# A change to a kernel

A Trainium2 kernel in Tile for eight cores. Each change is traced through the code before it is run; then its result is given, and at the end why.

## The inputs

From the reference program:

~~~python
D_MODEL = 1024
BATCH = 1
SEQ = 1024
DEPTH = 1
CHUNK = 64
N_META = 16
D_MIX = D_MODEL
EPS = 1e-6
CONV_CH = D_MIX // 2
CONV_GROUPS = 8
CONV_K_MIX = 3
GDN_HEADS = 4
GDN_HEAD_DIM = 128
GDN_W = GDN_HEADS * GDN_HEAD_DIM
CONV_K_QKV = 4
GDN_CHUNK = CHUNK
PROJ_COLS = 3 * CONV_CH + 3 * GDN_W + GDN_W + 2 * GDN_HEADS
SPLIT_AT = [CONV_CH, 2 * CONV_CH, 3 * CONV_CH, 3 * CONV_CH + 3 * GDN_W,
            3 * CONV_CH + 4 * GDN_W, 3 * CONV_CH + 4 * GDN_W + GDN_HEADS]
N_GROUPS = 4
EXPERTS_PER_GROUP = 8
N_EXPERTS = N_GROUPS * EXPERTS_PER_GROUP
TOP_K = 2
D_EXPERT = D_MODEL // 2
EXPERT_BLOCK = 128
kernel_name = "hymba_conv_gdn_hmoe_layer"
_drawn_inputs = setup_float32
def setup_float32(seed: int = 0) -> dict:
    key = jax.random.key(0)
    ks = jax.random.split(key, 24)
    f32 = jnp.float32
    nrm = lambda k, shape, scale: jax.random.normal(k, shape, f32) * scale
    gain = lambda k, shape: 1.0 + 0.02 * jax.random.normal(k, shape, f32)
    dt = jnp.exp(jax.random.uniform(ks[8], (DEPTH, GDN_HEADS), f32,
                                    math.log(1e-3), math.log(1e-1)))
    dt_bias = dt + jnp.log(-jnp.expm1(-dt))
    a_log = jnp.log(jax.random.uniform(ks[7], (DEPTH, GDN_HEADS), f32, 1.0, 16.0))
    return {
        'x': jax.random.normal(ks[0], (BATCH, SEQ, D_MODEL), f32),
        'meta_tokens': nrm(ks[1], (N_META, D_MODEL), 1.0),
        'mix_norm_w': gain(ks[2], (DEPTH, D_MODEL)),
        'w_in': nrm(ks[3], (DEPTH, D_MODEL, PROJ_COLS), D_MODEL ** -0.5),
        'conv_mix_w': nrm(ks[4], (DEPTH, CONV_K_MIX, CONV_CH), CONV_K_MIX ** -0.5),
        'conv_mix_norm_w': gain(ks[5], (DEPTH, CONV_CH)),
        'qkv_conv_w': nrm(ks[6], (DEPTH, CONV_K_QKV, 3 * GDN_W), CONV_K_QKV ** -0.5),
        'a_log': a_log,
        'dt_bias': dt_bias,
        'gdn_norm_w': gain(ks[9], (DEPTH, GDN_HEAD_DIM)),
        'w_out': nrm(ks[10], (DEPTH, D_MIX, D_MODEL), D_MIX ** -0.5),
        'ffn_norm_w': gain(ks[11], (DEPTH, D_MODEL)),
        'w_group': nrm(ks[12], (DEPTH, D_MODEL, N_GROUPS), D_MODEL ** -0.5),
        'b_group': nrm(ks[13], (DEPTH, N_GROUPS), 0.01),
        'w_router': nrm(ks[14], (DEPTH, D_MODEL, N_GROUPS, EXPERTS_PER_GROUP), D_MODEL ** -0.5),
        'b_router': nrm(ks[15], (DEPTH, N_GROUPS, EXPERTS_PER_GROUP), 0.01),
        'w_gate': nrm(ks[16], (DEPTH, N_EXPERTS, D_MODEL, D_EXPERT), D_MODEL ** -0.5),
        'w_up': nrm(ks[17], (DEPTH, N_EXPERTS, D_MODEL, D_EXPERT), D_MODEL ** -0.5),
        'w_down': nrm(ks[18], (DEPTH, N_EXPERTS, D_EXPERT, D_MODEL), D_EXPERT ** -0.5),
        'final_norm_w': gain(ks[19], (D_MODEL,)),
    }
def setup_float32(seed=0):
    import zlib
    import numpy as np
    out = dict(_drawn_inputs(seed))
    spreads = {}
    factors = {'conv_mix_norm_w': 8.118,
     'gdn_norm_w': 12.555,
     'b_group': 33.129,
     'b_router': 25.236,
     'final_norm_w': 8.064,
     'ffn_norm_w': 4.712}
    for name, (base, spread) in spreads.items():
        noise = np.random.default_rng([zlib.crc32(name.encode()), seed]).standard_normal(out[name].shape)
        drawn = base * np.exp(spread * noise) if base else spread * noise
        out[name] = jnp.asarray(drawn.astype(out[name].dtype))
    for name, factor in factors.items():
        out[name] = (out[name] * factor).astype(out[name].dtype)
    return out
def setup_inputs():
    return {k: jnp.asarray(v).astype(jnp.bfloat16) for k, v in setup_float32(0).items()}
~~~

## The kernel

This version passes the check below. Parts that the changes do not touch are left out, as marked.

~~~python
import contextlib
import math
import numpy as np
import ml_dtypes
import concourse.bass as bass
from concourse import mybir
from concourse.kernels.custom_comms.mesh import (
    tile_mesh_allgather_device,
    tile_mesh_alltoall_device,
)
F32 = mybir.dt.float32
BF16 = mybir.dt.bfloat16
F16 = mybir.dt.float16
U32 = mybir.dt.uint32
AF = mybir.ActivationFunctionType
ALU = mybir.AluOpType
AX = mybir.AxisListType
P = 128
NH = 16
PADC = 3
NT = PADC + NH + P
NK = NH + P
KD = 8
EPS = 1e-6
GROUPS = [list(range(8))]
LEVELS = [1, 2, 4, 8, 16, 32, 64]
F32_TABLES = ("tri", "ones", "tri5", "blk16", "strict", "strict5", "blk")
def input_shard_spec():
    return {}
def _tables():
    j = np.arange(P)[:, None]
    i = np.arange(P)[None, :]
# ... lines 33 to 58 left out
    idb = (j == i).astype(ml_dtypes.bfloat16)
# ... lines 60 to 62 left out
    return np.ascontiguousarray(f32), np.ascontiguousarray(masks), np.ascontiguousarray(m16), idb, m01
def kernel(tc, ins, outs):
    _build(tc, ins, outs, None)
def _build(tc, ins, outs, dbg):
# ... lines 67 to 69 left out
    V, S, G, T, SY = nc.vector, nc.scalar, nc.gpsimd, nc.tensor, nc.sync
# ... lines 71 to 76 left out
    xn2_all = nc.dram_tensor("xn2_all", [1024, 1024], BF16)
    ysend = [nc.dram_tensor(f"ysend{n}", [1024, 512], BF16) for n in range(2)]
    pid = SY.partition_id()
    x = ins["x"][0]
    w_in = ins["w_in"][0].rearrange("(k p) n -> p k n", p=P)
    w_out = ins["w_out"][0].rearrange("(k p) n -> p k n", p=P)
    with tc.sbuf_pool(name="c", bufs=1) as cp, tc.sbuf_pool(name="w", bufs=1) as wp, \
            tc.psum_pool(name="pa", bufs=1) as pp, tc.psum_pool(name="pacc", bufs=1) as pacc:
        ph = contextlib.ExitStack()
        sp = ph.enter_context(tc.sbuf_pool(name="s", bufs=1))
        def ps(shape, dt=F32, tag="p"):
            return pp.tile(shape, dt, name="p" + tag, tag=tag, bufs={"p": 4, "f": 2}[tag])
        def acc(shape, n):
            return pacc.tile(shape, F32, name=f"hacc{n}")
        def wchunk(shape, src, after=None):
            t = wp.tile(shape, BF16, name="wk", tag="w", bufs=12)
            if after is not None:
                V.tensor_copy(t[0:1, 0, 0:1], after)
            SY.dma_start(out=t[:], in_=src)
            return t
        def acc(shape, n):
            return pacc.tile(shape, F32, name=f"hacc{n}")
        order = tc.manual_schedule()
        order.__enter__()
        LNEXP = "natural_log_exp_and_others"
        S.preload_act_table_set(LNEXP)
        xm = cp.tile([P, 1024], BF16, name="xm")
        SY.dma_start(out=xm[:], in_=x[bass.ds(pid * 128, 128), :])
        hx = sp.tile([32, 1024], BF16, name="hx", tag="k0")
        SY.dma_start(out=hx[0:NH], in_=x[bass.ds((pid * 128 + 1008) % 1024, NH), :])
        m01 = cp.tile([P, 2], F32, name="m01")
        SY.dma_start(out=m01[:], in_=c_m01[bass.ds(pid, 1), :].rearrange("o t -> (o t)").partition_broadcast(P))
        wbc = sp.tile([P, 1024], BF16, name="wbc", tag="k3")
        S.dma_start(out=wbc[:], in_=ins["mix_norm_w"][0, :].partition_broadcast(P))
        cf = cp.tile([P, t_f32.shape[1]], F32, name="cf")
        S.dma_start(out=hx[16:32], in_=ins["meta_tokens"][:, :])
        S.dma_start(out=cf[:], in_=c_f32[:, :])
        cm = cp.tile([P, t_mk.shape[1]], F32, name="cm")
        wab = cp.tile([P, KD, 8], BF16, name="wab")
        G.dma_start(out=wab[:], in_=w_in[:, :, 3584:3592])
        wrows = sp.tile([72, P], BF16, name="wrows")
        G.dma_start(out=wrows[0:48, :], in_=ins["qkv_conv_w"][0].rearrange("j (t p) -> (j t) p", p=P))
        idb = cp.tile([P, P], BF16, name="idb")
        G.dma_start(out=idb[:], in_=c_idb[:, :])
        abw = sp.tile([P, 2, 5], BF16, name="abw")
        V.memset(abw[:], 0.0)
        G.dma_start(out=abw[:, 0, 0:4], in_=ins["a_log"][0, :].partition_broadcast(P))
        G.dma_start(out=abw[:, 1, 0:4], in_=ins["dt_bias"][0, :].partition_broadcast(P))
        G.dma_start(out=wrows[48:60, :], in_=ins["conv_mix_w"][0].rearrange("j (t p) -> (j t) p", p=P))
        G.dma_start(out=wrows[60:64, :], in_=ins["conv_mix_norm_w"][0].rearrange("(t p) -> t p", p=P))
        G.dma_start(out=wrows[64:72, :], in_=ins["ffn_norm_w"][0].rearrange("(t p) -> t p", p=P))
        wc = {}
        mf = cp.tile([P, t_f16.shape[1]], F16, name="mf")
        for nm, c0 in (("k", 2048), ("q", 1536), ("v", 2560), ("z", 3072), ("gc", 512), ("u", 1024), ("gb", 0)):
# ... lines 131 to 136 left out
        gnw = cp.tile([P, P], BF16, name="gnw")
        SY.dma_start(out=gnw[:], in_=ins["gdn_norm_w"][0, :].partition_broadcast(P))
        wr = sp.tile([P, KD, 36], BF16, name="wr")
        SY.dma_start(out=wr[:, :, 0:4], in_=ins["w_group"][0].rearrange("(k p) n -> p k n", p=P))
        SY.dma_start(out=wr[:, :, 4:36], in_=ins["w_router"][0].rearrange("(k p) g e -> p k (g e)", p=P))
        rb = sp.tile([P, 36], BF16, name="rb")
        SY.dma_start(out=rb[:, 0:4], in_=ins["b_group"][0, :].partition_broadcast(P))
        SY.dma_start(out=rb[:, 4:36], in_=ins["b_router"][0].rearrange("g e -> (g e)").partition_broadcast(P))
        fbc = cp.tile([P, 1024], BF16, name="fbc")
        SY.dma_start(out=fbc[:], in_=ins["ffn_norm_w"][0, :].partition_broadcast(P))
        lbc = cp.tile([P, 1024], BF16, name="lbc")
        SY.dma_start(out=lbc[:], in_=ins["final_norm_w"][:].partition_broadcast(P))
        zt = sp.tile([P, 512], BF16, name="zt", tag="ya")
        V.memset(zt[:], 0.0)
        for n in range(2):
            SY.dma_start(out=ysend[n][:, :].rearrange("(r p) f -> p r f", p=P), in_=zt[:].unsqueeze(1).to_broadcast([P, 8, 512]))
        ew = [[None] * 3 for _ in range(4)]
        def load_expert(g, i, after=None):
            src = ins[("w_gate", "w_up", "w_down")[i]][0][bass.ds(pid + 8 * g, 1)].rearrange("o (k p) n -> p (o k) n", p=P)
            ew[g][i] = wchunk([P, 4, 1024] if i == 2 else [P, KD, 512], src, after)
        for i in range(3):
# ... lines 158 to 170 left out
        def rms_scale(src, n, width, name, jp=None, halves=1):
            jp = jp or sp
            junk = jp.tile([P, width], BF16, name="junk", tag="junk")
            ss = cp.tile([P, halves], F32, name=name + "ss")
            hw = width // halves
            for q in range(halves):
                S.activation(junk[:n, q * hw:(q + 1) * hw], src[:, q * hw:(q + 1) * hw], AF.Square, accum_out=ss[:n, q:q + 1])
            if halves == 2:
                G.tensor_tensor(out=ss[:n, 0:1], in0=ss[:n, 0:1], in1=ss[:n, 1:2], op=ALU.add)
            r = cp.tile([P, 1], F32, name=name + "r")
            G.tensor_scalar(out=r[:n], in0=ss[:n, 0:1], scalar1=1.0 / width, scalar2=EPS, op0=ALU.mult, op1=ALU.add)
            G.tensor_tensor(out=r[:n], in0=r[:n], in1=MH[:n], op=ALU.pow)
            return r
        xn = sp.tile([P, 1024], F32, name="xn", tag="f0")
        hn = sp.tile([32, 1024], F32, name="hn", tag="f1")
        xhi = sp.tile([P, KD, NT], BF16, name="xhi", tag="xhi")
        xlo = sp.tile([P, KD, NT], BF16, name="xlo", tag="xlo")
# ... lines 188 to 194 left out
        V.scalar_tensor_tensor(out=hn[:], in0=hx[:], scalar=rh[0:32], in1=wbc[0:32], op0=ALU.mult, op1=ALU.mult)
# ... lines 196 to 201 left out
        pt = ps([P, KD, 32])
        for k in range(KD):
            T.transpose(pt[:, k, :], hn[:, k * 128:(k + 1) * 128], ident[0:32, 0:32])
        hsel = sp.tile([P, KD, NH], F32, name="hsel")
        V.tensor_scalar(out=hsel[:], in0=pt[:, :, 0:NH], scalar1=m01[:, 0:1], scalar2=None, op0=ALU.mult)
        V.scalar_tensor_tensor(out=hsel[:], in0=pt[:, :, NH:], scalar=m01[:, 1:2], in1=hsel[:], op0=ALU.mult, op1=ALU.add)
        S.copy(xhi[:, :, PADC:PADC + NH], hsel[:])
        V.tensor_tensor(out=xlo[:, :, PADC:PADC + NH], in0=hsel[:], in1=xhi[:, :, PADC:PADC + NH], op=ALU.subtract)
        dbg("xhi", xhi[:])
        def proj_cm(pslice, wt, ct, t0, n, k0=0, k1=KD):
            for k in range(k0, k1):
                for s, src in enumerate((xhi, xlo)):
                    T.matmul(pslice, lhsT=wt[:, k, ct * 128:(ct + 1) * 128], rhs=src[:, k, t0:t0 + n],
                             start=(k == 0 and s == 0), stop=(k == KD - 1 and s == 1))
        def proj_tm(pslice, t0, rhs, k0=0, k1=KD):
            n = pslice.shape[0]
            for k in range(k0, k1):
                for s, src in enumerate((xhi, xlo)):
                    T.matmul(pslice, lhsT=src[:, k, t0:t0 + n], rhs=rhs(k), start=(k == 0 and s == 0), stop=(k == KD - 1 and s == 1))
        ab = sp.tile([P, 2, 5], F32, name="ab")
# ... lines 222 to 227 left out
        ah = sp.tile([NH, 8], F32, name="ah")
# ... lines 229 to 231 left out
        s5 = sp.tile([64, 2, 4], F32, name="s5")
        V.tensor_tensor(out=s5[:], in0=pa5[:].rearrange("p (s h) -> p s h", s=2), in1=sel[0:64].unsqueeze(1).to_broadcast([64, 2, 4]), op=ALU.mult)
        V.tensor_reduce(out=ab[0:64, :, 4:5], in_=s5[:], axis=AX.X, op=ALU.add)
        s5b = sp.tile([64, 2, 4], F32, name="s5b")
        V.tensor_tensor(out=s5b[:], in0=abw[0:64, :, 0:4], in1=sel[0:64].unsqueeze(1).to_broadcast([64, 2, 4]), op=ALU.mult)
        w5 = sp.tile([P, 2, 5], F32, name="w5")
        V.tensor_copy(w5[:], abw[:])
        V.tensor_reduce(out=w5[0:64, :, 4:5], in_=s5b[:], axis=AX.X, op=ALU.add)
        ptw = ps([P, 72], BF16, "f")
        T.transpose(ptw[:], wrows[:], idb[0:72, 0:72])
        wv = sp.tile([P, 72], F32, name="wv")
        V.tensor_copy(wv[:], ptw[:])
        qkv = sp.tile([P, 12, NK], F32, name="qkv", tag="b")
        cacc = sp.tile([P, 12, NK], F32, name="cacc", tag="a")
        conv_ps = {}
        def conv_mm(b):
            conv_ps[b] = pj = ps([P, 3, NT])
            for i in range(3):
                t = 3 * b + i
                proj_cm(pj[:, i, :], wc["kqv"[t // 4]], t % 4, 0, NT)
        def conv_ew(b):
            pj = conv_ps[b]
            info = [(i, t, (t + 4 if t < 4 else t - 4 if t < 8 else t), NH if 4 <= t < 8 else 0) for i, t in enumerate(range(3 * b, 3 * b + 3))]
            for i, t, wt, lo in info:
                S.activation(cacc[:, t, lo:], pj[:, i, lo:NK], AF.Copy, scale=wv[:, wt:wt + 1])
            for j in range(1, 4):
                for i, t, wt, lo in info:
                    V.scalar_tensor_tensor(out=cacc[:, t, lo:], in0=pj[:, i, j + lo:j + NK], scalar=wv[:, j * 12 + wt:j * 12 + wt + 1],
                                           in1=cacc[:, t, lo:], op0=ALU.mult, op1=ALU.add)
        conv_mm(0)
        y8 = sp.tile([P, 5], F32, name="y8")
        V.tensor_tensor(out=y8[:], in0=ab[:, 0, :], in1=w5[:, 1, :], op=ALU.add)
        t8 = sp.tile([P, 5], F32, name="t8")
        V.scalar_tensor_tensor(out=t8[:], in0=y8[:], scalar=-1.0, in1=y8[:], op0=ALU.mult, op1=ALU.min)
        S.activation(t8[:], t8[:], AF.Exp)
        S.activation(t8[:], t8[:], AF.Ln, bias=col(0))
        ea = sp.tile([P, 5], F32, name="ea")
        S.activation(ea[:], w5[:, 0, :], AF.Exp)
        be = sp.tile([P, 5], F32, name="be")
        S.activation(be[:], ab[:, 1, :], AF.Exp, scale=-1.0)
        V.scalar_tensor_tensor(out=t8[:], in0=y8[:], scalar=0.0, in1=t8[:], op0=ALU.max, op1=ALU.add)
        gg = sp.tile([P, 5], F32, name="gg")
        V.scalar_tensor_tensor(out=gg[:], in0=t8[:], scalar=-1.0, in1=ea[:], op0=ALU.mult, op1=ALU.mult)
        V.tensor_scalar(out=gg[:, 4:5], in0=gg[:, 4:5], scalar1=LT64, scalar2=None, op0=ALU.mult)
        V.tensor_scalar(out=be[:], in0=be[:], scalar1=1.0, scalar2=None, op0=ALU.add)
        V.reciprocal(be[:], be[:])
        gcol = sp.tile([P, 2, 5, P], F32, name="gcol", tag="f1")
# ... lines 279 to 287 left out
        gc = sp.tile([P, 2, 5], F32, name="gc")
        V.tensor_copy(gc[:], pg[:])
        eg = sp.tile([P, 5], F32, name="eg")
        S.activation(eg[:], gc[:, 0], AF.Exp)
        ekd = sp.tile([P, 5], F32, name="ekd")
        V.tensor_tensor(out=ekd[:], in0=gc[:, 1], in1=gc[:, 0], op=ALU.subtract)
        V.tensor_scalar(out=ekd[:], in0=ekd[:], scalar1=0.0, scalar2=None, op0=ALU.min)
        S.activation(ekd[:], ekd[:], AF.Exp)
        al = sp.tile([P, 5], F32, name="al")
        S.activation(al[:], gc[:, 1], AF.Exp)
        bg = sp.tile([P, 5], F32, name="bg")
        G.tensor_tensor(out=bg[:], in0=be[:], in1=eg[:], op=ALU.mult)
        ekm = sp.tile([64, 4], F32, name="ekm")
        G.tensor_scalar(out=ekm[:], in0=sel[0:64], scalar1=ekd[0:64, 4:5], scalar2=None, op0=ALU.mult)
# ... lines 302 to 306 left out
        E = sp.tile([P, 5, P], F32, name="E", tag="k0")
        for h in range(4):
            V.tensor_scalar(out=E[:, h, :], in0=pG[:, h, :], scalar1=gc[:, 0, h:h + 1], scalar2=0.0, op0=ALU.subtract, op1=ALU.min)
        qg = sp.tile([P, 4, P], F32, name="qg", tag="qg")
# ... lines 311 to 313 left out
        V.tensor_scalar(out=E[0:64, 4, 0:64], in0=pG5[:], scalar1=gc[0:64, 0, 4:5], scalar2=0.0, op0=ALU.subtract, op1=ALU.min)
# ... lines 315 to 318 left out
        EsB = sp.tile([P, 5, P], F32, name="EsB", tag="k1")
        G.tensor_tensor(out=EsB[:, 0:4], in0=E[:, 0:4], in1=strict.unsqueeze(1).to_broadcast([P, 4, P]), op=ALU.mult)
        G.tensor_tensor(out=EsB[0:64, 4, 0:64], in0=E[0:64, 4, 0:64], in1=strict5[0:64, 0:64], op=ALU.mult)
        G.tensor_tensor(out=E[:, 0:4], in0=E[:, 0:4], in1=tri.unsqueeze(1).to_broadcast([P, 4, P]), op=ALU.mult)
# ... lines 323 to 327 left out
        V.tensor_tensor(out=EsB[:, 0:4], in0=EsB[:, 0:4], in1=pB[:], op=ALU.mult)
        V.tensor_tensor(out=EsB[0:64, 4, 0:64], in0=EsB[0:64, 4, 0:64], in1=pB5[:], op=ALU.mult)
# ... lines 330 to 332 left out
        sq = sp.tile([P, 3, 4, P], F32, name="sq", tag="f1")
        V.tensor_tensor(out=sq[:, 0, :, :], in0=kr[:, :, NH:], in1=kr[:, :, NH:], op=ALU.mult)
        V.tensor_tensor(out=sq[:, 1, :, 0:NH], in0=kr[:, :, 0:NH], in1=kr[:, :, 0:NH], op=ALU.mult)
        conv_ew(3)
        S.activation(qkv[:, 8:12, :], cacc[:, 8:12, :], AF.Silu)
        V.tensor_tensor(out=sq[:, 2, :, :], in0=qr[:, :, NH:], in1=qr[:, :, NH:], op=ALU.mult)
# ... lines 339 to 341 left out
        kn = sp.tile([P, 4, NK], F32, name="kn", tag="kn")
        qn = sp.tile([P, 4, P], F32, name="qn", tag="qn")
# ... lines 344 to 356 left out
        R = sp.tile([P, 4, 2, P], F32, name="R", tag="c")
        def l2(i):
            src, dst, n, sc = parts[i]
            S.activation(sq[:, i, :, 0:n], pns[i][:], AF.Ln, bias=EPSC)
            if sc is None:
                S.activation(sq[:, i, :, 0:n], sq[:, i, :, 0:n], AF.Exp, scale=-0.5)
            else:
                S.activation(sq[:, i, :, 0:n], sq[:, i, :, 0:n], AF.Exp, scale=-0.5, bias=sc)
            V.tensor_tensor(out=dst, in0=sq[:, i, :, 0:n], in1=src, op=ALU.mult)
# ... lines 366 to 368 left out
        V.tensor_tensor(out=R[:, :, 0, :], in0=pv[:], in1=be[:, 0:4].unsqueeze(2).to_broadcast([P, 4, P]), op=ALU.mult)
        zs = sp.tile([P, 512], F32, name="zs", tag="k4")
        S.copy(zs[:], pz[:])
        kc = kn[:, :, NH:]
        vh = sp.tile([P, 64], F32, name="vh")
        G.tensor_copy(vh[:].rearrange("p (h t) -> p h t", h=4), vc[:, :, 0:NH])
        kh = sp.tile([P, 64], F32, name="kh")
        G.tensor_copy(kh[:].rearrange("p (h t) -> p h t", h=4), kn[:, :, 0:NH])
        NC2 = P + 2
        ya = sp.tile([P, 4, P], F32, name="ya", tag="ya")
        ysq = sp.tile([P, 4, P], F32, name="ysq", tag="ysq")
        def conv_branch():
            t1 = PADC + NH
            def ew(ct, pj):
                cs = sp.tile([P, NC2], F32, name="cs", bufs=2)
                S.copy(cs[:], pj[:, 1])
                V.tensor_tensor(out=cs[:], in0=cs[:], in1=pj[:, 2], op=ALU.mult)
                av = sp.tile([P, P], F32, name="av", bufs=2)
                S.activation(av[:], cs[:, 0:P], AF.Copy, scale=wv[:, 48 + ct:49 + ct])
                for j in range(1, 3):
                    V.scalar_tensor_tensor(out=av[:], in0=cs[:, j:j + P], scalar=wv[:, 48 + 4 * j + ct:49 + 4 * j + ct], in1=av[:], op0=ALU.mult, op1=ALU.add)
                V.tensor_tensor(out=ya[:, ct, :], in0=av[:], in1=pj[:, 0, 0:P], op=ALU.mult)
                G.tensor_tensor(out=ysq[:, ct, :], in0=ya[:, ct, :], in1=ya[:, ct, :], op=ALU.mult)
# ... lines 392 to 403 left out
        filler = conv_branch()
        def fill(n=1):
            for _ in range(n):
                next(filler, None)
        U = sp.tile([P, 5, P], F32, name="U", tag="k3")
        G.memset(U[:, 4, :], 0.0)
        TT = sp.tile([P, 5, P], F16, name="TT", tag="TT")
        Tm = sp.tile([P, 5, P], F16, name="Tm", tag="Tm")
        G.tensor_copy(Tm[:], ident16.unsqueeze(1).to_broadcast([P, 5, P]))
        Yall = sp.tile([P, 6, 5, P], F16, name="Yall", tag="a")
# ... lines 414 to 416 left out
        U16 = sp.tile([P, 5, P], F16, name="U16", tag="U16")
# ... lines 418 to 423 left out
        V.tensor_tensor(out=U[:, 0:2], in0=pK[:, 0:2], in1=EsB[:, 0:2], op=ALU.mult)
        V.tensor_tensor(out=U[:, 2:4], in0=pK[:, 2:4], in1=EsB[:, 2:4], op=ALU.mult)
        V.tensor_tensor(out=U[0:64, 4, 0:64], in0=pK5[:], in1=EsB[0:64, 4, 0:64], op=ALU.mult)
        for a, b in chains:
            V.tensor_tensor(out=U16[:, a:b], in0=U[:, a:b], in1=ident.unsqueeze(1).to_broadcast([P, b - a, P]), op=ALU.add)
        R5 = sp.tile([64, P], F32, name="R5")
        kd = sp.tile([P, 4, P], F32, name="kd", tag="kd")
        kd5 = sp.tile([64, 4, P], F32, name="kd5", tag="kd5")
        k5 = sp.tile([64, P], F32, name="k5")
        intra = sp.tile([P, 4, P], F32, name="intra", tag="intra")
        R16 = sp.tile([P, 4, 2, P], F16, name="R16", tag="R16")
        R516 = sp.tile([64, P], F16, name="R516")
# ... lines 436 to 446 left out
        Ulo = sp.tile([P, 5, P], F16, name="Ulo", tag="Ulo")
        def cols(t, b, odd, h=None):
            v = t if h is None else t[:, h]
            r = ("p s (c two b) -> p s c two b" if h is None else "p (c two b) -> p c two b")
            v = v.rearrange(r, two=2, b=b)
            return v[:, :, :, odd, :] if h is None else v[:, :, odd, :]
        def half(pt, b):
            return pt.rearrange("p s (c b) -> p s c b", b=b)
        def lmb(l, n):
            return lmT(l).rearrange("p (c b) -> p c b", b=LEVELS[l]).unsqueeze(1).to_broadcast([P, n, 64 // LEVELS[l], LEVELS[l]])
        for a, b in chains:
# ... lines 458 to 462 left out
            V.tensor_tensor(out=TT[:, a:b], in0=U16[:, a:b], in1=lm0.unsqueeze(1).to_broadcast([P, n, P]), op=ALU.mult)
        def side_work():
            for h in range(4):
                S.activation(R[:, h, 1, :], pk[:, h, :], AF.Copy, scale=bg[:, h:h + 1])
# ... lines 467 to 484 left out
        ze = sp.tile([P, 512], F32, name="ze", tag="k2")
        zg = sp.tile([P, 4, P], F32, name="zg", tag="zg")
        recv = sp.tile([P, 8, 256], F32, name="recv", tag="b")
        S0 = sp.tile([P, 8, 64], F32, name="S0")
# ... lines 489 to 492 left out
        for l in range(1, len(LEVELS)):
            b = LEVELS[l]
            Y = Ys[l - 1]
# ... lines 496 to 514 left out
        sol = sp.tile([P, 4, 2, P], F32, name="sol", tag="f0")
        s16 = sp.tile([P, 4, 2, P], F16, name="s16", tag="s16")
        r16 = sp.tile([P, 4, 2, P], F16, name="r16", tag="R16")
        sol5 = sp.tile([64, P], F32, name="sol5")
        s516 = sp.tile([64, P], F16, name="s516")
        r516 = sp.tile([64, P], F16, name="r516")
# ... lines 521 to 538 left out
        V.tensor_tensor(out=r516[:], in0=R5[:], in1=p51[:], op=ALU.subtract)
# ... lines 540 to 546 left out
        V.tensor_tensor(out=sol5[:], in0=s516[:], in1=p52[:], op=ALU.add)
# ... lines 548 to 550 left out
        pack = sp.tile([P, 4, 2, 256], F32, name="pack", tag="a")
# ... lines 552 to 566 left out
        inc1 = cc1.remote_dma_broadcast_einops(recv[:], pack[:].rearrange("p h a f -> p (h a) f"), remote_sem=sem1a, rearrange="R P S F -> S P R F")
        cc1.wait_inc(sem1a, inc1, acquire=[recv[:]])
        pQ = ps([P, 4, P])
        for h in range(4):
            T.matmul(pQ[:, h, :], lhsT=w(h), rhs=intra[:, h, :], start=True, stop=True)
        QE = sp.tile([P, 4, P], F32, name="QE", tag="k1")
        V.tensor_tensor(out=QE[:], in0=qg[:], in1=pQ[:], op=ALU.subtract)
        fill(8)
        st = sp.tile([P, 8, 64], F32, name="st", tag="f1")
# ... lines 576 to 582 left out
        fill(100)
        cc1.wait_inc(sem1b, inc2, acquire=[S0[:]])
        cc1_.__exit__(None, None, None)
        pO = ps([P, 4, P])
# ... lines 587 to 590 left out
        py = ps([P, 4, P], F32, "f")
        T.matmul(py[:], lhsT=blk, rhs=ysq[:], start=True, stop=True)
        S.activation(ysq[:], py[:], AF.Ln, scale=1.0 / 64, bias=EPSC)
        S.activation(ysq[:], ysq[:], AF.Exp, scale=-0.5)
        oss = sp.tile([P, 4], F32, name="oss")
        oj = sp.tile([P, P], F32, name="oj")
        for h in range(4):
            S.activation(oj[:], pO[:, h, :], AF.Square, accum_out=oss[:, h:h + 1])
        S.activation(oss[:], oss[:], AF.Ln, scale=1.0 / 128, bias=EPSC)
        S.activation(oss[:], oss[:], AF.Exp, scale=-0.5)
        for ct in range(4):
            V.scalar_tensor_tensor(out=ya[:, ct, :], in0=ysq[:, ct, :], scalar=wv[:, 60 + ct:61 + ct], in1=ya[:, ct, :], op0=ALU.mult, op1=ALU.mult)
        dbg("ya", ya[:])
        yhi = sp.tile([P, 8, P], BF16, name="yhi", tag="xhi")
        ylo = sp.tile([P, 8, P], BF16, name="ylo", tag="xlo")
        S.copy(yhi[:, 0:4, :], ya[:])
        G.tensor_tensor(out=ylo[:, 0:4, :], in0=ya[:], in1=yhi[:, 0:4, :], op=ALU.subtract)
        wrf = sp.tile([P, KD, 40], F32, name="wrf")
# ... lines 609 to 611 left out
        rbf = sp.tile([P, 40], F32, name="rbf")
# ... lines 613 to 615 left out
        hacc = [pacc.tile([P, 512], F32, name=f"hacc{n}") for n in range(2)]
        def out_mm(ks, first, last, ns):
            for n in ns:
                for k in ks:
                    for src in (yhi, ylo):
                        T.matmul(hacc[n][:], lhsT=src[:, k, :], rhs=wout[k // 4][:, k % 4, n * 512:(n + 1) * 512],
                                 start=(first and k == ks[0] and src is yhi), stop=(last and k == ks[-1] and src is ylo))
# ... lines 623 to 625 left out
        o = sp.tile([P, 4, P], F32, name="o", tag="k3")
        pt = ps([P, 4, P])
# ... lines 628 to 634 left out
        V.tensor_tensor(out=ylo[:, 4:8, :], in0=pt[:], in1=yhi[:, 4:8, :], op=ALU.subtract)
        out_mm(range(4, 8), False, True, (0,))
        out_mm(range(4, 8), False, True, (1,))
        wm = sp.tile([P, 8, 4], F32, name="wm")
        vals = sp.tile([P, 8, 4, 3], F16, name="vals")
# ... lines 640 to 644 left out
        h2 = cp.tile([P, 1024], F32, name="h2")
        hT = sp.tile([P, KD, P], F32, name="hT", tag="c")
# ... lines 647 to 659 left out
        xb = sp.tile([P, 1024], BF16, name="xb", tag="k2")
        def gather_half(n):
            ns = slice(n * 512, n * 512 + 512)
            V.scalar_tensor_tensor(out=xb[:, ns], in0=h2[:, ns], scalar=r2[:], in1=fbc[:, ns], op0=ALU.mult, op1=ALU.mult)
            return cc2.remote_dma_broadcast_einops(xn2_all[:, ns], xb[:, ns], remote_sem=sem2[n], repeat="R p f -> S (R p) f")
        inc_x = [gather_half(0), None]
        lg = sp.tile([P, 40], F32, name="lg")
        V.scalar_tensor_tensor(out=lg[:], in0=pl[:], scalar=r2[:], in1=rbf[:], op0=ALU.mult, op1=ALU.add)
        gm = sp.tile([P, 8], F32, name="gm")
        gi = sp.tile([P, 8], U32, name="gi")
        V.max(gm[:], lg[:, 0:8])
        V.max_index(gi[:], gm[:], lg[:, 0:8])
        ngm = sp.tile([P, 1], F32, name="ngm")
        G.tensor_scalar(out=ngm[:], in0=gm[:, 0:1], scalar1=-1.0, scalar2=None, op0=ALU.mult)
        ge = sp.tile([P, 4], F32, name="ge")
        gs = sp.tile([P, 2], F32, name="gs")
        S.activation(ge[:], lg[:, 0:4], AF.Exp, bias=ngm[:], accum_out=gs[:, 0:1])
        gif = sp.tile([P, 1], F32, name="gif")
        V.tensor_copy(gif[:], gi[:, 0:1])
        gpen = sp.tile([P, 4], F32, name="gpen")
        V.tensor_scalar(out=gpen[:], in0=iota32[:, 0:4], scalar1=gif[:], scalar2=-1.0e30, op0=ALU.not_equal, op1=ALU.mult)
        el = sp.tile([P, 4, 8], F32, name="el")
        V.tensor_tensor(out=el[:], in0=lg[:, 8:40].rearrange("p (g e) -> p g e", g=4), in1=gpen[:].unsqueeze(2).to_broadcast([P, 4, 8]), op=ALU.add)
        elf = el[:].rearrange("p g e -> p (g e)")
        em = sp.tile([P, 8], F32, name="em")
        ei = sp.tile([P, 8], U32, name="ei")
        V.max(em[:], elf)
        ed = sp.tile([P, 1], F32, name="ed")
        S.activation(ed[:], em[:, 0:1], AF.Exp, scale=-1.0, bias=em[:, 1:2])
        V.max_index(ei[:], em[:], elf)
        eif = sp.tile([P, 2], F32, name="eif")
        V.tensor_copy(eif[:], ei[:, 0:2])
        w12 = sp.tile([P, 2], F32, name="w12")
# ... lines 693 to 695 left out
        wtok = sp.tile([P, 2, 32], F32, name="wtok")
        for s in range(2):
            V.tensor_scalar(out=wtok[:, s, :], in0=iota32, scalar1=eif[:, s:s + 1], scalar2=w12[:, s:s + 1], op0=ALU.is_equal, op1=ALU.mult)
        wsend = sp.tile([P, 8, 4], F32, name="wsend")
# ... lines 700 to 702 left out
        inc_x[1] = gather_half(1)
        cc2.wait_inc(sem2[2], inc_w, acquire=[wm[:]])
        mk = sp.tile([P, 8, 4], F16, name="mk")
        V.tensor_scalar(out=mk[:], in0=wm[:], scalar1=0.0, scalar2=None, op0=ALU.is_gt)
# ... lines 707 to 715 left out
        posm = cp.tile([P, 8, 4], F32, name="posm")
        V.scalar_tensor_tensor(out=posm[:], in0=ppos[:], scalar=1.0, in1=mk[:], op0=ALU.add, op1=ALU.mult)
        most = cp.tile([1, 1], U32, name="most")
        V.tensor_reduce(out=most[:], in_=pcnt[:], axis=AX.X, op=ALU.max)
        cc2.wait_inc(sem2[0], inc_x[0], acquire=[xn2_all[:, 0:512]])
        cc2.wait_inc(sem2[1], inc_x[1], acquire=[xn2_all[:, 512:1024]])
        cc2_.__exit__(None, None, None)
        nmost = nc.values_load(most[0:1, 0:1], min_val=0, max_val=1024)
        with tc.If(nmost > 128, preferred_fallthrough_block=False):
            rpos = sp.tile([P, 8, 4], F32, name="rpos")
            rwm = sp.tile([P, 8, 4], F32, name="rwm")
            rvals = sp.tile([P, 8, 3], F16, name="rvals")
            rtmp = sp.tile([P, 8, 4], F32, name="rtmp")
# ... lines 729 to 732 left out
            with tc.For_i(0, (nmost - 1) // 128):
                with tc.For_i(0, 4) as g:
                    V.tensor_copy(rvals[:, :, 1], rwm[:, :, 0])
                    psl = ps([P, 3])
                    for r in range(8):
                        oh = sp.tile([P, P], F16, name="roh", bufs=2)
                        V.tensor_scalar(out=oh[:], in0=iota16, scalar1=rpos[:, r, 0:1], scalar2=None, op0=ALU.is_equal)
                        T.matmul(psl[:], lhsT=oh[:], rhs=rvals[:, r, :], start=(r == 0), stop=(r == 7))
                    ri = sp.tile([P, 2], U32, name="ri")
                    rv = sp.tile([P, 3], F32, name="rv")
# ... lines 743 to 745 left out
                    rx = sp.tile([P, 1024], BF16, name="rx", tag="k0")
# ... lines 747 to 750 left out
                    rxT = sp.tile([P, KD, P], BF16, name="rxT", tag="k3")
                    V.tensor_copy(rxT[:], ptx[:])
                    pgu = []
                    for i in range(2):
                        wt = sp.tile([P, KD, 512], BF16, name="rw", tag="ab"[i])
# ... lines 756 to 761 left out
                    sg = sp.tile([P, 4, P], F32, name="sg", tag="ya")
                    S.activation(sg[:], pgu[0][:], AF.Silu)
                    hid = sp.tile([P, 4, P], BF16, name="rhid", tag="TT")
                    V.tensor_tensor(out=hid[:], in0=sg[:], in1=pgu[1][:], op=ALU.mult)
                    wt = sp.tile([P, 4, 1024], BF16, name="rw", tag="a")
                    SY.dma_start(out=wt[:], in_=ins["w_down"][0][bass.ds(pid + 8 * g, 1)].rearrange("o (k p) n -> p (o k) n", p=P))
                    for n in range(2):
                        pyd = ps([P, 512])
                        for m in range(4):
                            T.matmul(pyd[:], lhsT=hid[:, m, :], rhs=wt[:, m, n * 512:(n + 1) * 512], start=(m == 0), stop=(m == 3))
                        ye = sp.tile([P, 512], BF16, name="rye", tag="k1")
                        V.tensor_scalar(out=ye[:], in0=pyd[:], scalar1=rv[:, 1:2], scalar2=None, op0=ALU.mult)
                        G.indirect_dma_start(out=ysend[n][:, :], out_offset=bass.IndirectOffsetOnAxis(ap=ri[:, 1:2], axis=0), in_=ye[:], in_offset=None,
# ... lines 775 to 781 left out
        slv = cp.tile([P, 4, 3], F32, name="slv")
        gidx = cp.tile([P, 4], U32, name="gidx")
        sidx = cp.tile([P, 4], U32, name="sidx")
        psls = []
        for g in range(4):
            psl = ps([P, 3])
            for r in range(8):
                oh = sp.tile([P, P], F16, name="oh", bufs=16)
                V.tensor_scalar(out=oh[:], in0=iota16, scalar1=posm[:, r, g:g + 1], scalar2=None, op0=ALU.is_equal)
                T.matmul(psl[:], lhsT=oh[:], rhs=vals[:, r, g, :], start=(r == 0), stop=(r == 7))
            psls.append(psl)
            if g > 0:
                V.tensor_copy(gidx[:, g - 1:g], psls[g - 1][:, 0:1])
                V.tensor_copy(slv[:, g - 1, :], psls[g - 1][:])
        V.tensor_copy(gidx[:, 3:4], psls[3][:, 0:1])
        V.tensor_copy(slv[:, 3, :], psls[3][:])
        def fetch(g):
            xg = sp.tile([P, 1024], BF16, name=f"xg{g}", tag=("kn", "qn", "qg", "intra")[g])
            G.indirect_dma_start(out=xg[:], out_offset=None, in_=xn2_all[:, :], in_offset=bass.IndirectOffsetOnAxis(ap=gidx[:, g:g + 1], axis=0))
            return xg
        xg4 = [fetch(g) for g in range(4)]
# ... lines 803 to 808 left out
        def tpose(g):
            ptx = ps([P, KD, P], BF16, "f")
            for k in range(KD):
                T.transpose(ptx[:, k, :], xg4[g][:, k * 128:(k + 1) * 128], idb[:])
            xgTs[g] = xgT = sp.tile([P, KD, P], BF16, name="xgT", tag=("kd", "kd5")[g % 2])
            V.tensor_copy(xgT[:, 0:4], ptx[:, 0:4])
            S.copy(xgT[:, 4:8], ptx[:, 4:8])
        def gate_up(g):
            xgT = xgTs[g]
            pgt = ps([P, 4, P])
            put = ps([P, 4, P])
            for m in range(4):
                for k in range(KD):
                    T.matmul(pgt[:, m, :], lhsT=ew[g][0][:, k, m * 128:(m + 1) * 128], rhs=xgT[:, k, :], start=(k == 0), stop=(k == KD - 1))
            sg = sp.tile([P, 4, P], F32, name="sg", tag=("ya", "ysq")[g % 2])
            S.activation(sg[:], pgt[:], AF.Silu)
            for m in range(4):
                for k in range(KD):
                    T.matmul(put[:, m, :], lhsT=ew[g][1][:, k, m * 128:(m + 1) * 128], rhs=xgT[:, k, :], start=(k == 0), stop=(k == KD - 1))
            hids[g] = hid = sp.tile([P, 4, P], BF16, name=f"hid{g}", tag=("TT", "Tm", "U16", "Ulo")[g])
            V.tensor_tensor(out=hid[:], in0=sg[:], in1=put[:], op=ALU.mult)
        def down(g, n):
            pyd = ps([P, 512])
            for m in range(4):
                T.matmul(pyd[:], lhsT=hids[g][:, m, :], rhs=ew[g][2][:, m, n * 512:(n + 1) * 512], start=(m == 0), stop=(m == 3))
            ye = sp.tile([P, 512], BF16, name="ye", tag=("k0", "k1", "k3", "k4")[g])
            if g % 2 == 0:
                V.tensor_scalar(out=ye[:], in0=pyd[:], scalar1=slv[:, g, 1:2], scalar2=None, op0=ALU.mult)
            else:
                S.activation(ye[:], pyd[:], AF.Copy, scale=slv[:, g, 1:2])
            sc = G.indirect_dma_start(out=ysend[n][:, :], out_offset=bass.IndirectOffsetOnAxis(ap=sidx[:, g:g + 1], axis=0), in_=ye[:], in_offset=None,
                                      bounds_check=1023, oob_is_err=False).ins
            tc.declare_no_dep(sc, group=f"scatter{n}", reason="a core holds one row a token at most: the scatters write different rows")
            tc.add_to_no_dep_group(f"scatter{n}", sc)
# ... lines 843 to 847 left out
        yr = [sp.tile([P, 8, 512], BF16, name=f"yr{n}", tag="ab"[n]) for n in range(2)]
        og = [wp.tile([P, 2, 8, 256], BF16, name="wk", tag="w", bufs=12) for n in range(1)]
        tpose(2)
        gate_up(1)
        og.append(wp.tile([P, 2, 8, 256], BF16, name="wk", tag="w", bufs=12))
        ogp = [og[q // 2][:, q % 2] for q in range(4)]
        cc3_ = tc.collective(replica_groups=GROUPS, shared_outs=[yr[0][:], yr[1][:], og[0][:], og[1][:]], sems=6)
        cc3 = cc3_.__enter__()
        sem3 = cc3.sems
        down(0, 0)
        tpose(3)
# ... lines 859 to 861 left out
        down(2, 0)
        down(3, 0)
        inc_y = [cc3.remote_dma_broadcast_einops(yr[0][:], ysend[0][:, :], remote_sem=sem3[0], rearrange="R (S p) f -> S p R f")]
        for g in range(4):
            down(g, 1)
        inc_y.append(cc3.remote_dma_broadcast_einops(yr[1][:], ysend[1][:, :], remote_sem=sem3[1], rearrange="R (S p) f -> S p R f"))
        pf = [acc([P, 512], n) for n in range(2)]
        hf = sp.tile([P, 1024], F32, name="hf", tag="f0")
        for n in range(2):
            cc3.wait_inc(sem3[n], inc_y[n], acquire=[yr[n][:]])
            for r in range(8):
                T.matmul(pf[n][:], lhsT=idb[:], rhs=yr[n][:, r, :], start=(r == 0), stop=(r == 7))
            V.tensor_tensor(out=hf[:, n * 512:(n + 1) * 512], in0=pf[n][:], in1=h2[:, n * 512:(n + 1) * 512], op=ALU.add)
        rf = rms_scale(hf[:], P, 1024, "rf", sp, halves=2)
        ob = sp.tile([P, 1024], BF16, name="ob", tag="xhi")
        out = outs[0][0].rearrange("(r p) f -> p r f", p=P)
        inc_o = []
        for q in range(4):
            qs = slice(q * 256, q * 256 + 256)
            V.scalar_tensor_tensor(out=ob[:, qs], in0=hf[:, qs], scalar=rf[:], in1=lbc[:, qs], op0=ALU.mult, op1=ALU.mult)
            inc_o.append(cc3.remote_dma_broadcast_einops(ogp[q], ob[:, qs], remote_sem=sem3[2 + q], repeat="R p f -> S p R f"))
        for q in range(4):
            cc3.wait_inc(sem3[2 + q], inc_o[q], acquire=[ogp[q]])
            SY.dma_start(out=out[:, :, q * 256:q * 256 + 256], in_=ogp[q])
        cc3_.__exit__(None, None, None)
        order.__exit__(None, None, None)
        ph.close()
~~~

## The check

Each version is built for the chip and then run in the instruction-level simulator with its race detector on. The run must end, and the outputs must be finite and agree with the reference within bounds. A version can fail by a data race, a semaphore race, a deadlock, NaN or inf, wrong values, a read of memory that it has not written, or a refusal by the build. The simulator fills memory that was never written with NaN and refuses most reads of bytes that still belong to an earlier tile. Tile gives a tile its slot at its first write; tiles of one tag take their slots in the order in which the code first writes them, while other ready work may be reordered; a deadlock over slots is found when the kernel is built.

## Change 1, to the kernel above

~~~diff
--- before.py
+++ after.py
@@ -4,10 +4,8 @@
 import ml_dtypes
 import concourse.bass as bass
 from concourse import mybir
-from concourse.kernels.custom_comms.mesh import (
-    tile_mesh_allgather_device,
-    tile_mesh_alltoall_device,
-)
+from concourse.libnrt import ArmIdentity
+from concourse.replica_groups import get_dma_mask_from_physical
 F32 = mybir.dt.float32
 BF16 = mybir.dt.bfloat16
 F16 = mybir.dt.float16
@@ -24,6 +22,7 @@
 EPS = 1e-6
 GROUPS = [list(range(8))]
 LEVELS = [1, 2, 4, 8, 16, 32, 64]
+YCOLS = [(0, 768), (768, 1024)]
 F32_TABLES = ("tri", "ones", "tri5", "blk16", "strict", "strict5", "blk")
 def input_shard_spec():
     return {}
@@ -75,7 +74,7 @@
     c_mk = nc.inline_tensor(t_mk, name="c_mk")
     c_m01 = nc.inline_tensor(t_m01, name="c_m01")
     xn2_all = nc.dram_tensor("xn2_all", [1024, 1024], BF16)
-    ysend = [nc.dram_tensor(f"ysend{n}", [1024, 512], BF16) for n in range(2)]
+    ysend = [nc.dram_tensor(f"ysend{n}", [1024, b - a], BF16) for n, (a, b) in enumerate(YCOLS)]
     pid = SY.partition_id()
     x = ins["x"][0]
     w_in = ins["w_in"][0].rearrange("(k p) n -> p k n", p=P)
@@ -146,10 +145,10 @@
         SY.dma_start(out=fbc[:], in_=ins["ffn_norm_w"][0, :].partition_broadcast(P))
         lbc = cp.tile([P, 1024], BF16, name="lbc")
         SY.dma_start(out=lbc[:], in_=ins["final_norm_w"][:].partition_broadcast(P))
-        zt = sp.tile([P, 512], BF16, name="zt", tag="ya")
+        zt = sp.tile([P, 768], BF16, name="zt", tag="ya")
         V.memset(zt[:], 0.0)
         for n in range(2):
-            SY.dma_start(out=ysend[n][:, :].rearrange("(r p) f -> p r f", p=P), in_=zt[:].unsqueeze(1).to_broadcast([P, 8, 512]))
+            SY.dma_start(out=ysend[n][:, :].rearrange("(r p) f -> p r f", p=P), in_=zt[:, 0:YCOLS[n][1] - YCOLS[n][0]].unsqueeze(1).to_broadcast([P, 8, YCOLS[n][1] - YCOLS[n][0]]))
         ew = [[None] * 3 for _ in range(4)]
         def load_expert(g, i, after=None):
             src = ins[("w_gate", "w_up", "w_down")[i]][0][bass.ds(pid + 8 * g, 1)].rearrange("o (k p) n -> p (o k) n", p=P)
@@ -765,13 +764,14 @@
                     V.tensor_tensor(out=hid[:], in0=sg[:], in1=pgu[1][:], op=ALU.mult)
                     wt = sp.tile([P, 4, 1024], BF16, name="rw", tag="a")
                     SY.dma_start(out=wt[:], in_=ins["w_down"][0][bass.ds(pid + 8 * g, 1)].rearrange("o (k p) n -> p (o k) n", p=P))
+                    ye = sp.tile([P, 1024], BF16, name="rye", tag="k1")
                     for n in range(2):
                         pyd = ps([P, 512])
                         for m in range(4):
                             T.matmul(pyd[:], lhsT=hid[:, m, :], rhs=wt[:, m, n * 512:(n + 1) * 512], start=(m == 0), stop=(m == 3))
-                        ye = sp.tile([P, 512], BF16, name="rye", tag="k1")
-                        V.tensor_scalar(out=ye[:], in0=pyd[:], scalar1=rv[:, 1:2], scalar2=None, op0=ALU.mult)
-                        G.indirect_dma_start(out=ysend[n][:, :], out_offset=bass.IndirectOffsetOnAxis(ap=ri[:, 1:2], axis=0), in_=ye[:], in_offset=None,
+                        V.tensor_scalar(out=ye[:, n * 512:(n + 1) * 512], in0=pyd[:], scalar1=rv[:, 1:2], scalar2=None, op0=ALU.mult)
+                    for n, (c0, c1) in enumerate(YCOLS):
+                        G.indirect_dma_start(out=ysend[n][:, :], out_offset=bass.IndirectOffsetOnAxis(ap=ri[:, 1:2], axis=0), in_=ye[:, c0:c1], in_offset=None,
                                              bounds_check=1023, oob_is_err=False)
                     V.tensor_copy(rtmp[:], rpos[:])
                     V.tensor_copy(rpos[:, :, 0:3], rtmp[:, :, 1:4])
@@ -783,18 +783,19 @@
         gidx = cp.tile([P, 4], U32, name="gidx")
         sidx = cp.tile([P, 4], U32, name="sidx")
         psls = []
+        def slot_out(g):
+            V.tensor_copy(gidx[:, g:g + 1], psls[g][:, 0:1])
+            V.tensor_copy(slv[:, g, :], psls[g][:])
         for g in range(4):
             psl = ps([P, 3])
             for r in range(8):
                 oh = sp.tile([P, P], F16, name="oh", bufs=16)
                 V.tensor_scalar(out=oh[:], in0=iota16, scalar1=posm[:, r, g:g + 1], scalar2=None, op0=ALU.is_equal)
                 T.matmul(psl[:], lhsT=oh[:], rhs=vals[:, r, g, :], start=(r == 0), stop=(r == 7))
+                if r == 2 and g > 0:
+                    slot_out(g - 1)
             psls.append(psl)
-            if g > 0:
-                V.tensor_copy(gidx[:, g - 1:g], psls[g - 1][:, 0:1])
-                V.tensor_copy(slv[:, g - 1, :], psls[g - 1][:])
-        V.tensor_copy(gidx[:, 3:4], psls[3][:, 0:1])
-        V.tensor_copy(slv[:, 3, :], psls[3][:])
+        slot_out(3)
         def fetch(g):
             xg = sp.tile([P, 1024], BF16, name=f"xg{g}", tag=("kn", "qn", "qg", "intra")[g])
             G.indirect_dma_start(out=xg[:], out_offset=None, in_=xn2_all[:, :], in_offset=bass.IndirectOffsetOnAxis(ap=gidx[:, g:g + 1], axis=0))
@@ -828,14 +829,17 @@
             hids[g] = hid = sp.tile([P, 4, P], BF16, name=f"hid{g}", tag=("TT", "Tm", "U16", "Ulo")[g])
             V.tensor_tensor(out=hid[:], in0=sg[:], in1=put[:], op=ALU.mult)
         def down(g, n):
-            pyd = ps([P, 512])
-            for m in range(4):
-                T.matmul(pyd[:], lhsT=hids[g][:, m, :], rhs=ew[g][2][:, m, n * 512:(n + 1) * 512], start=(m == 0), stop=(m == 3))
-            ye = sp.tile([P, 512], BF16, name="ye", tag=("k0", "k1", "k3", "k4")[g])
-            if g % 2 == 0:
-                V.tensor_scalar(out=ye[:], in0=pyd[:], scalar1=slv[:, g, 1:2], scalar2=None, op0=ALU.mult)
-            else:
-                S.activation(ye[:], pyd[:], AF.Copy, scale=slv[:, g, 1:2])
+            c0, c1 = YCOLS[n]
+            ye = sp.tile([P, c1 - c0], BF16, name="ye", tag=("k0", "k1", "k3", "k4")[g] if n == 0 else f"ye{g % 2}")
+            for i, a in enumerate(range(c0, c1, 512)):
+                b = min(a + 512, c1)
+                pyd = ps([P, b - a])
+                for m in range(4):
+                    T.matmul(pyd[:], lhsT=hids[g][:, m, :], rhs=ew[g][2][:, m, a:b], start=(m == 0), stop=(m == 3))
+                if (g + n + i) % 2 == 0:
+                    V.tensor_scalar(out=ye[:, a - c0:b - c0], in0=pyd[:], scalar1=slv[:, g, 1:2], scalar2=None, op0=ALU.mult)
+                else:
+                    S.activation(ye[:, a - c0:b - c0], pyd[:], AF.Copy, scale=slv[:, g, 1:2])
             sc = G.indirect_dma_start(out=ysend[n][:, :], out_offset=bass.IndirectOffsetOnAxis(ap=sidx[:, g:g + 1], axis=0), in_=ye[:], in_offset=None,
                                       bounds_check=1023, oob_is_err=False).ins
             tc.declare_no_dep(sc, group=f"scatter{n}", reason="a core holds one row a token at most: the scatters write different rows")
@@ -845,13 +849,14 @@
         gate_up(0)
         for i in (1, 2):
             load_expert(3, i, xg4[3][0:1, 0:1])
-        yr = [sp.tile([P, 8, 512], BF16, name=f"yr{n}", tag="ab"[n]) for n in range(2)]
+        yr0 = sp.tile([P, 8, 512], BF16, name="yr0", tag="b")
+        yr1 = sp.tile([P, 2, 8, 256], BF16, name="yr1", tag="a")
         og = [wp.tile([P, 2, 8, 256], BF16, name="wk", tag="w", bufs=12) for n in range(1)]
         tpose(2)
         gate_up(1)
         og.append(wp.tile([P, 2, 8, 256], BF16, name="wk", tag="w", bufs=12))
         ogp = [og[q // 2][:, q % 2] for q in range(4)]
-        cc3_ = tc.collective(replica_groups=GROUPS, shared_outs=[yr[0][:], yr[1][:], og[0][:], og[1][:]], sems=6)
+        cc3_ = tc.collective(replica_groups=GROUPS, shared_outs=[yr0[:], yr1[:], og[0][:], og[1][:]], sems=7)
         cc3 = cc3_.__enter__()
         sem3 = cc3.sems
         down(0, 0)
@@ -859,29 +864,50 @@
         gate_up(2)
         down(1, 0)
         gate_up(3)
+        S.preload_act_table_set(LNEXP)
         down(2, 0)
         down(3, 0)
-        inc_y = [cc3.remote_dma_broadcast_einops(yr[0][:], ysend[0][:, :], remote_sem=sem3[0], rearrange="R (S p) f -> S p R f")]
+        parts_y = ((0, 512, yr0[:], ysend[0], 0), (512, 768, yr1[:, 0], ysend[0], 512), (768, 1024, yr1[:, 1], ysend[1], 0))
+        def exchange(i):
+            a, b, dst, src, c0 = parts_y[i]
+            return cc3.remote_dma_broadcast_einops(dst, src[:, c0:c0 + b - a], remote_sem=sem3[i], rearrange="R (S p) f -> S p R f")
+        inc_y = [exchange(0), exchange(1)]
         for g in range(4):
             down(g, 1)
-        inc_y.append(cc3.remote_dma_broadcast_einops(yr[1][:], ysend[1][:, :], remote_sem=sem3[1], rearrange="R (S p) f -> S p R f"))
+        inc_y.append(exchange(2))
         pf = [acc([P, 512], n) for n in range(2)]
         hf = sp.tile([P, 1024], F32, name="hf", tag="f0")
-        for n in range(2):
-            cc3.wait_inc(sem3[n], inc_y[n], acquire=[yr[n][:]])
+        fss = sp.tile([P, 2], F32, name="fss")
+        fj = sp.tile([P, 768], BF16, name="fj", tag="junk")
+        for n, (a, b, src, _, _) in enumerate(parts_y):
+            cc3.wait_inc(sem3[n], inc_y[n], acquire=[src])
+            pt = pf[a // 512][:, a % 512:a % 512 + b - a]
             for r in range(8):
-                T.matmul(pf[n][:], lhsT=idb[:], rhs=yr[n][:, r, :], start=(r == 0), stop=(r == 7))
-            V.tensor_tensor(out=hf[:, n * 512:(n + 1) * 512], in0=pf[n][:], in1=h2[:, n * 512:(n + 1) * 512], op=ALU.add)
-        rf = rms_scale(hf[:], P, 1024, "rf", sp, halves=2)
-        ob = sp.tile([P, 1024], BF16, name="ob", tag="xhi")
+                T.matmul(pt, lhsT=idb[:], rhs=src[:, r], start=(r == 0), stop=(r == 7))
+            V.tensor_tensor(out=hf[:, a:b], in0=pt, in1=h2[:, a:b], op=ALU.add)
+            if n > 0:
+                c0 = (0, 0, 768)[n]
+                S.activation(fj[:, 0:b - c0], hf[:, c0:b], AF.Square, accum_out=fss[:, n - 1:n])
+            if n == 1:
+                G.tensor_scalar(out=fss[:, 0:1], in0=fss[:, 0:1], scalar1=1.0 / 1024, scalar2=EPS, op0=ALU.mult, op1=ALU.add)
+        rf = sp.tile([P, 1], F32, name="rf")
+        S.activation(rf[:], fss[:, 1:2], AF.Ln, scale=1.0 / 1024, bias=fss[:, 0:1])
+        S.activation(rf[:], rf[:], AF.Exp, scale=-0.5)
         out = outs[0][0].rearrange("(r p) f -> p r f", p=P)
-        inc_o = []
         for q in range(4):
             qs = slice(q * 256, q * 256 + 256)
-            V.scalar_tensor_tensor(out=ob[:, qs], in0=hf[:, qs], scalar=rf[:], in1=lbc[:, qs], op0=ALU.mult, op1=ALU.mult)
-            inc_o.append(cc3.remote_dma_broadcast_einops(ogp[q], ob[:, qs], remote_sem=sem3[2 + q], repeat="R p f -> S p R f"))
+            V.scalar_tensor_tensor(out=ogp[q][:, 0], in0=hf[:, qs], scalar=rf[:], in1=lbc[:, qs], op0=ALU.mult, op1=ALU.mult)
+        phys = {ArmIdentity(k, n=128).logical: k for k in range(128)}
+        for arm in tc.SwitchCoreId([mybir.EngineType.Pool], n=128):
+            rank = arm.logical % 8
+            root = ArmIdentity(phys[arm.logical - rank], n=128)
+            mask = lambda r: get_dma_mask_from_physical(phys[root.logical + r], int(root))
+            for q in range(4):
+                if rank == 0:
+                    cc3.wait_inc(sem3[3 + q], sum(mask(r).bit_count() for r in range(1, 8)), acquire=[ogp[q]])
+                else:
+                    cc3.remote_dma(ogp[q][:, rank], ogp[q][:, 0], remote_sem=sem3[3 + q], pid=root.pa.pnc, routing_id=root.pa.rid, dma_engine_mask=mask(rank))
         for q in range(4):
-            cc3.wait_inc(sem3[2 + q], inc_o[q], acquire=[ogp[q]])
             SY.dma_start(out=out[:, :, q * 256:q * 256 + 256], in_=ogp[q])
         cc3_.__exit__(None, None, None)
         order.__exit__(None, None, None)
~~~

### Trace

1. The diff, in order.
 - Imports: the mesh helpers go; `ArmIdentity` and `get_dma_mask_from_physical` come.
 - `YCOLS` is (0,768),(768,1024); `ysend[0]` becomes [1024,768] and `ysend[1]` [1024,256].
 - `zt` is 768 wide, tag "ya".
 - Overflow loop: one `ye` [P,1024], tag "k1", then two scatters.
 - `slot_out(g-1)` moves to r == 2 of the next g.
 - `down` uses `YCOLS`, with new tags `ye0`/`ye1`.
 - `yr0` (tag "b"), `yr1` (tag "a"), `sems=7`.
 - An activation table preload after `gate_up(3)`.
 - Three exchanges; the sum of squares in two parts through `fss`, `fj`, `rf`.
 - The result goes to `ogp[q][:, 0]`; Pool arms send it to rank 0 instead of broadcasting.

2. Zero fill and widths. `zt` takes 768*2 = 1536 B, below `ya` at 4*128*4 = 2048 B in the same tag. For n=0 the source is `zt[:, 0:768]` broadcast to [P,8,768]; for n=1 it is `zt[:, 0:256]`. Both match `ysend[n]` viewed as [128,8,w], so all 1024 rows are zeroed.

3. Overflow loop. `ye` is 2048 B in "k1", whose `E`-sized tile `EsB` is 2560 B. n=0 writes columns 0:512 and n=1 writes 512:1024, before either scatter. The scatters read 0:768 and 768:1024, matching the destination row widths. Every byte read has been written.

4. `slot_out`. At g=1, r=2, `psls` holds one entry, so `psls[0]` exists; at g=3 it reads `psls[2]`; after the loop `slot_out(3)` reads the last. Do the "p" slots run out? There are four, and each tile is evacuated early in the next g, so two or so are live. The groups of g-1 are closed at r == 7 before the copy, and each tile has its own bank. The reads are ordered behind the matmuls by Tile.

5. `down(g,0)`: the range gives a=0,b=512 and a=512,b=768. The first `pyd` is [P,512], one bank; the second [P,256]. `ye` columns written are 0:512 and 512:768, all of it. `down(g,1)`: a=768,b=1024, columns 0:256. Parity: g=0,n=0 uses V then S; g=1,n=0 uses S then V; g=0,n=1 uses S. ACT Copy with a [P,1] scale is legal. `ye0` is first used by g=0 and again by g=2, which must wait for the scatter of g=0 to read it. Does the no-dependency group drop that? Its stated reason and group name concern scatters among themselves; V's or S's write of the new `ye` is not a member, so the release of the old tile stands. New space is 512 B twice plus a few small columns, against the removed `rms_scale` columns.

6. Table preload. It follows the last Silu of `gate_up(3)` in the code. Later ACT work is Copy, Square, Ln and Exp. The Trainium skill's ScalarE page states that cheap functions such as copy appear in every set and that the ln/exp set holds both anchors, so no wrong table follows from the order.

7. Exchanges. `parts_y[1]` reads `ysend[0][:, 512:768]` into `yr1[:, 0]`, [P,8,256]; `parts_y[2]` reads `ysend[1][:, 0:256]` into `yr1[:, 1]`. Per partition 8*512*2 = 8192 B for `yr0` and 2*8*256*2 = 8192 B for `yr1`, as before. exchanges 0 and 1 follow all four n=0 scatters, exchange 2 follows all n=1 scatters. Semaphores 0, 1, 2 serve one exchange each, so no wait can be met by another's increments.

8. PSUM of the final sum. n=0 uses all of `pf[0]`. n=1 uses `pf[1][:, 0:256]`, n=2 `pf[1][:, 256:512]`. The n=2 `start=True` clears the bits of the whole bank, but n=1's group has closed by r=7 and the data stay. V reads 0:256 while PE could write 256:512 of the same bank: a collision? It is one Tile tensor, and Tile serializes same-bank accesses of two engines within a tensor. Closed.

9. Norm. At n=1 the Square covers `hf[:, 0:768]` into `fss[:,0]`; both pieces (n=0 and n=1) are written by then. At n=2 it covers 768:1024, with `fj[:, 0:256]`. Pool makes `fss0/1024 + EPS`; Ln has scale 1/1024 on `fss1` with that bias, giving ln(mean+EPS); Exp with -0.5 gives the inverse root. The value equals the earlier formula.

10. Final send. `ogp[q][:, 0]` is [P,256], written by V after `cc3` entry, where `og` is among the shared outputs. On rank r>0 the arm sends slot 0 into rank 0's slot r. Slots 1 to 7 at rank 0 have disjoint writers and slot 0 is local. Semaphores 3+q run 3..6, within 7, one per q. The root expects the sum of the mask bits of seven senders, and each sender passes the same mask with the same root. The arms' waits precede the output DMA through `acquire=[ogp[q]]`.

11. What do cores 1 to 7 read? `SY.dma_start(out=out[:, :, ...], in_=ogp[q])` runs on every core, outside the arms. There only slot 0 was written; slots 1..7 get no data, since nobody sends to a non-root. Their output rows 128..1023 (in local order) are therefore not the result. Whether that fails depends on two things not printed: whether the check takes outputs of non-root cores, and whether entering the shared outputs claims the bytes of `og` from the earlier "w" weights. By the printed lines `og` is declared in `shared_outs` and, in the rank 0 arms, named in an `acquire`. The root's copy is whole: slot 0 by V, slots 1..7 by remote writes, and the rank index equals the row block.

12. Weighing. The arithmetic, shapes, slots and semaphores all hold. The one serious doubt is step 11: seven cores copy unfilled slots. The design collects the result at rank 0 on purpose, and rank 0's output is complete and ordered by `cc3.wait_inc(sem3[3 + q], ...)`, the line that closes the riskiest new access there. If the non-root read is enforced, the failure is a read of bytes never written under that tile. The forecast leans to a pass, with G as the alternative.

Verdict before the run: it passes the check (chance of passing: 60 in 100).

### Result

The version read memory that it had not written, or went out of bounds.

~~~text
concourse.bass_interp.WorkerFailure: Worker process crashed during simulation: 2 (exit code 1), 4 (exit code 1), 5 (exit code 1), 6 (exit code 1), 7 (exit code 1), 8 (exit code 1)
Worker 2 raised RuntimeError: Attempt to read data for sbuf tensor wk_1923 (id: 222) accessed memory that's potentially conflicting with
- wk_176 (line 91, id: 32)
(The other workers' errors are in this exception's `raised`, and on stderr.)
~~~

## Why change 1 failed

Another version passed the same check. Against the failing version (the hunks that bear on the fault; 6 others are left out):

~~~diff
--- before.py
+++ after.py
@@ -855,6 +861,8 @@
         tpose(2)
         gate_up(1)
         og.append(wp.tile([P, 2, 8, 256], BF16, name="wk", tag="w", bufs=12))
+        for t in og:
+            G.memset(t[:], 0.0)
         ogp = [og[q // 2][:, q % 2] for q in range(4)]
         cc3_ = tc.collective(replica_groups=GROUPS, shared_outs=[yr0[:], yr1[:], og[0][:], og[1][:]], sems=7)
         cc3 = cc3_.__enter__()
@@ -907,8 +915,10 @@
                     cc3.wait_inc(sem3[3 + q], sum(mask(r).bit_count() for r in range(1, 8)), acquire=[ogp[q]])
                 else:
                     cc3.remote_dma(ogp[q][:, rank], ogp[q][:, 0], remote_sem=sem3[3 + q], pid=root.pa.pnc, routing_id=root.pa.rid, dma_engine_mask=mask(rank))
+        for n in range(2):
+            SY.dma_start(out=out[:, 0, n * 512:n * 512 + 512].rearrange("p (q f) -> p q f", q=2), in_=og[n][:, :, 0])
         for q in range(4):
-            SY.dma_start(out=out[:, :, q * 256:q * 256 + 256], in_=ogp[q])
+            SY.dma_start(out=out[:, 1:8, q * 256:q * 256 + 256], in_=ogp[q][:, 1:8])
         cc3_.__exit__(None, None, None)
         order.__exit__(None, None, None)
         ph.close()
~~~

The message reports a read of `wk_1923` while its bytes still belong to the earlier tile `wk_176`. Both are tag "w" tiles named `wk`: `og` tiles reuse slots that `wchunk` filled with weights. Every `wchunk` tile is written whole by its own DMA, so the tile read while partly unwritten is an `og` tile.

On a core of rank r > 0, the only local write to an `og` tile is `scalar_tensor_tensor(out=ogp[q][:, 0], ...)`, block 0 of eight. The remote sends go to rank 0 alone, so blocks 1 to 7 receive nothing. Yet every core runs `SY.dma_start(out=out[:, :, ...], in_=ogp[q])`, which reads all eight blocks: seven of eight still belong to the old weight tile. Before the change, a broadcast filled every block on every core. The crashed workers named are 2, 4, 5, 6, 7, 8. The message prints no reading line, but the code reads an `og` tile in only two places: `remote_dma` reads block 0, which is written, and this output DMA reads all eight blocks.

The repair adds `G.memset(t[:], 0.0)` for both `og` tiles, so every byte has a writer. Splitting the output DMA into block 0 and blocks 1:8 does not remove the read of unsent blocks. Non-root cores still output zeros there, which the check accepted.

On a chip the read would copy stale weight bytes into non-root outputs. Root's output would be complete; whether non-root outputs matter is not printed, so harm is unclear.

The trace in hindsight. Step 11 found the place: "There only slot 0 was written; slots 1..7 get no data". It then made failure depend on whether non-root outputs are compared and on what `shared_outs` claims. The first was irrelevant: the check's own text refuses most reads of bytes that still belong to an earlier tile, whatever becomes of the output. For the second, `og` is made by `wp.tile(..., tag="w", bufs=12)`, the tag of the weights, and nothing printed writes blocks 1:8 on a non-root core. Step 12 then let rank 0's completeness outweigh seven cores' certain read.

Step 10 is right that the output DMA is ordered through `acquire=[ogp[q]]`: as called in this kernel, `wait_inc` executes nothing by itself, and it is the later read of the acquired buffer, here the DMA, that waits. After the join the read waits for the largest count that any arm announced, and the join pads the arms that announced less. On a non-root core the DMA is therefore released without any block having arrived, so the `acquire` that step 11 cites gives blocks 1:8 no data there.

Step 8 lets V read one half of the `pf[1]` bank against PE writes on Tile's same-bank serialization, which is sound. Step 3's `EsB` figure, 5*128*4 = 2560 B, is right.

To carry over. When a broadcast to every core becomes a send to one root, list for each non-root core which parts of the receive tile are still written, and check them against every unconditional read of that tile, above all where it reuses another tile's slot.
